# A change to a kernel

A Trainium2 kernel in raw Bass. Each change is traced through the code before it is run; then its result is given, and at the end why.

## The inputs

From the reference program:

~~~python
D_MODEL = 1024
BATCH = 1
SEQ = 1024
DEPTH = 1
MIX_WIDTH = D_MODEL
ATTN_WIDTH = MIX_WIDTH // 2
RET_WIDTH = MIX_WIDTH - ATTN_WIDTH
HEAD_DIM = 64
N_Q_HEADS = ATTN_WIDTH // HEAD_DIM
N_KV_HEADS = 2
GQA_GROUP = N_Q_HEADS // N_KV_HEADS
WINDOW = 128
BLOCK = 128
RET_HEADS = 4
RET_DK = RET_WIDTH // RET_HEADS
RET_DV = RET_WIDTH // RET_HEADS
CHUNK = 128
D_FF = 4 * D_MODEL
EPS = 1e-6
NEG_INF = -1e30
IN_SPLITS = (ATTN_WIDTH, N_KV_HEADS * HEAD_DIM, N_KV_HEADS * HEAD_DIM, RET_HEADS * RET_DK, RET_HEADS * RET_DK, RET_HEADS * RET_DV, RET_WIDTH)
IN_WIDTH = ATTN_WIDTH + 2 * N_KV_HEADS * HEAD_DIM + 2 * RET_HEADS * RET_DK + RET_HEADS * RET_DV + RET_WIDTH
kernel_name = 'hybrid_swa_sink_retention_adaln_block'
_drawn_inputs = setup_inputs
def setup_inputs(seed: int = 0) -> dict:
    key = jax.random.key(seed)
    ks = jax.random.split(key, 14)
    f32 = jnp.float32
    def normal(k, shape, scale):
        return jax.random.normal(k, shape, f32) * scale
    return {
        'x': normal(ks[0], (BATCH, SEQ, D_MODEL), 1.0),
        'c': normal(ks[1], (BATCH, D_MODEL), 1.0),
        'norm1_g': 1.0 + normal(ks[2], (DEPTH, D_MODEL), 0.05),
        'norm2_g': 1.0 + normal(ks[3], (DEPTH, D_MODEL), 0.05),
        'w_ada': normal(ks[4], (DEPTH, D_MODEL, 6 * D_MODEL), 0.5 * D_MODEL ** -0.5),
        'b_ada': normal(ks[5], (DEPTH, 6 * D_MODEL), 0.02),
        'w_in': normal(ks[6], (DEPTH, D_MODEL, IN_WIDTH), D_MODEL ** -0.5),
        'q_norm_g': 1.0 + normal(ks[7], (DEPTH, HEAD_DIM), 0.05),
        'k_norm_g': 1.0 + normal(ks[8], (DEPTH, HEAD_DIM), 0.05),
        'sinks': normal(ks[9], (DEPTH, N_Q_HEADS), 0.5),
        'ret_norm_g': 1.0 + normal(ks[10], (DEPTH, RET_WIDTH), 0.05),
        'w_out': normal(ks[11], (DEPTH, MIX_WIDTH, D_MODEL), MIX_WIDTH ** -0.5),
        'w_mlp1': normal(ks[12], (DEPTH, D_MODEL, D_FF), D_MODEL ** -0.5),
        'w_mlp2': normal(ks[13], (DEPTH, D_FF, D_MODEL), D_FF ** -0.5),
    }
def setup_inputs(seed=0):
    import zlib
    import numpy as np
    out = dict(_drawn_inputs(seed))
    spreads = {}
    factors = {'norm1_g': 3.787,
     'q_norm_g': 8.0,
     'k_norm_g': 8.0,
     'sinks': 200.0,
     'ret_norm_g': 7.364,
     'norm2_g': 8.0}
    for name, (base, spread) in spreads.items():
        noise = np.random.default_rng([zlib.crc32(name.encode()), seed]).standard_normal(out[name].shape)
        drawn = base * np.exp(spread * noise) if base else spread * noise
        out[name] = __import__('jax').numpy.asarray(drawn.astype(out[name].dtype))
    for name, factor in factors.items():
        out[name] = (out[name] * factor).astype(out[name].dtype)
    return out
~~~

## The kernel

This version passes the check below. Parts that the changes do not touch are left out, as marked.

~~~python
from contextlib import ExitStack
import concourse.bass as bass
from concourse import mybir
F32 = mybir.dt.float32
F32R = mybir.dt.float32r
ALU = mybir.AluOpType
ACT = mybir.ActivationFunctionType
AX_X = mybir.AxisListType.X
P = 128
D = 1024
S = 1024
KT = D // P
NB = S // P
HALF = 512
HEAD = 64
NQ, NKV = 8, 2
# ... lines 17 to 20 left out
IN_W = 2816
TK, TV, TQ, RQ, RK, RV, RG = 0, 1, 2, 6, 10, 14, 18
N_PROJ = IN_W // P
N_OUT = D // P
XS = 4
QUARTERS = 4
# ... lines 27 to 33 stand in the diff
C_ID, C_ONE, C_BLK, C_DIST, C_DEC, C_QDEC, C_KDEC = 0, 128, 256, 384, 640, 1152, 1664
C_CHUNK = 1668
C_W = 1672
# ... lines 37 to 54 left out
def hybrid_layer(nc, x, c, norm1_g, norm2_g, w_ada, b_ada, w_in, q_norm_g, k_norm_g, sinks,
                 ret_norm_g, w_out, w_mlp1, w_mlp2, consts, x_spill, out):
    ctx = ExitStack()
    with ctx:
        KB = 1024
        BASE = 16512
        ACTS, REG, WTS, TMP = BASE, BASE + 64 * KB, BASE + 160 * KB, BASE + 184 * KB
        def at(name, shape, off, dt=F32):
            return nc.alloc_sbuf_tensor_at(name, [P] + shape, dt, offset=off)
        act_hi = at("act_hi", [KT, S], ACTS, F32R)
        act_lo = at("act_lo", [KT, S], ACTS + 32 * KB, F32R)
        hn = at("hn", [KT, S], ACTS + 32 * KB)
        proj = at("proj", [N_PROJ, S], REG + 8 * KB)
        x1t = at("x1t", [KT, S], REG)
        hid_hi = at("hid_hi", [KT, S], REG + 32 * KB, F32R)
        hid_lo = at("hid_lo", [KT, S], REG + 64 * KB, F32R)
        w_raw = at("w_raw", [2, KT, P], WTS)
        w_hi = at("w_hi", [2, KT, P], WTS + 8 * KB, F32R)
        w_lo = at("w_lo", [2, KT, P], WTS + 16 * KB, F32R)
# ... lines 74 to 99 left out
        riq = at("riq", [2, HALF], TMPB + 8 * KB)
        pr = [at("pr0", [GQA, 2 * P], TMPB), at("pr1", [GQA, 2 * P], TMPB + 4 * KB)]
        prt = at("prt", [2, GQA * P], TMPB + 8 * KB)
        vnat = at("vnat", [NB, P], TMPB + 12 * KB)
        kdn = at("kdn", [RH, P], TMPB)
        rvn = at("rvn", [RH, P], TMPB + 2 * KB)
        inn = at("inn", [RH, P], TMPB + 4 * KB)
        qd = at("qd", [RH, P], TMPB + 6 * KB)
# ... lines 108 to 118 stand in the diff
        ost = at("ost", [NB, P], TMPB + 12 * KB)
        ps = ctx.enter_context(nc.psum_tensor("ps", [P, 8, HALF], F32))
        ident = cst[:, C_ID:C_ID + P]
# ... lines 122 to 124 left out
        HALVES = [slice(0, HALF), slice(HALF, S)]
# ... lines 126 to 131 left out
        def tokens(n):
            return slice(n * P, (n + 1) * P)
        def sem(name):
            return ctx.enter_context(nc.semaphore(name))
        s_cst, s_vrow, s_sink = sem("consts_loaded"), sem("vectors_loaded"), sem("sinks_loaded")
        s_c, s_id = sem("c_loaded"), sem("identity_loaded")
        s_xin = [sem(f"x_loaded_{n}") for n in range(NB)]
# ... lines 139 to 143 left out
        s_whi, s_wlo = sem("w_hi_ready"), sem("w_lo_ready")
        s_mmp, s_mma, s_mmb, s_mmm = (sem(n) for n in ("proj_done", "out_a_done", "out_b_done", "mlp_done"))
        s_evp, s_eva, s_evb, s_evm = (sem(n) for n in ("proj_stored", "out_a_added", "out_b_added", "mlp_evacuated"))
# ... lines 147 to 149 left out
        s_acc, s_adat, s_adar, s_ada = (sem("ada_partial_done"), sem("ada_turned"), sem("ada_banks_read"), sem("ada_ready"))
        s_hn, s_v1, s_hi1, s_act1, s_act1p = (sem("x_over_rms"), sem("modulated"), sem("modulated_hi"),
                                              sem("modulated_lo_by_vector"), sem("modulated_lo_by_pool"))
        s_dve = sem("vector_step")
        s_sqb, s_qss, s_sdq, s_riq, s_qn = (sem("qk_squares"), sem("qk_sums"), sem("qk_sd"), sem("qk_rms_inverse"),
# ... lines 155 to 159 left out
        s_pt, s_pe, s_pv, s_ao = (sem("probs_transposed"), sem("probs_t_ready"), sem("attention_done"),
                                  sem("attention_stored"))
        s_ahi, s_amix = sem("attention_hi"), sem("attention_split")
        s_rt, s_rvn, s_kdn = sem("ret_kv_transposed"), sem("ret_v_natural"), sem("ret_k_natural")
        s_in, s_inn, s_qd = sem("inner_done"), sem("inner_decayed"), sem("q_decayed")
        s_o, s_kv, s_st = sem("ret_out_done"), sem("ret_kv_done"), sem("state_ready")
        s_var, s_rsd, s_nmr, s_on = sem("ret_var"), sem("ret_sd"), sem("ret_norm_terms"), sem("ret_normed")
        s_ot, s_rvl, s_rhi, s_rmix = sem("ret_transposed"), sem("ret_gated"), sem("ret_hi"), sem("ret_split")
        s_sq2, s_sqa, s_ss2, s_sd2 = sem("x1_squares"), sem("x1_squares_summed"), sem("x1_sums"), sem("x1_sd")
# ... lines 169 to 172 left out
        def wait(eng, s, v):
            if not isinstance(v, int) or v > 0:
                eng.wait_ge(s, v)
# ... lines 176 to 185 stand in the diff
            return 2 if TQ <= t < TQ + GQA or T_A <= t < T_B else 1
        def loaded(t):
            return 16 * sum(n_loads(v) for v in range(t % 2, t + 1, 2))
        def k_tiles(t):
            return HK if isinstance(t, int) and T_A <= t < T_M else KT
        def pairs(eng, t0, n, step):
            assert t0 >= T_M and t0 + 2 * n < N_TILES
            with eng.Fori(0, n) as i:
                for s in range(2):
                    step(i * 2 + (t0 + s), s, i * 16 + loaded(t0 + s + 1))
        ACC1 = KT + 1
        NU = NB * NKV
        T_ATT = TQ + GQA
# ... lines 199 to 204 stand in the diff
        def _(sp):
            sp.dma_start(vrow[V_C:V_C + KT, :], c.rearrange("b (t p) -> (b t) p", p=P)).then_inc(s_c, 16)
            sp.dma_start(cst[:, 0:C_ONE], consts[:, 0:C_ONE]).then_inc(s_id, 16)
            for k in range(KT):
                for n in range(2 * k, min(2 * k + 2, NB)):
# ... lines 210 to 218 left out
            w_out_r = w_out[0][NQ * HEAD:, :].rearrange("(k p) n -> p k n", p=P)
            w1_k = w_mlp1[0].rearrange("(k p) n -> p k n", p=P)
            w2_k = w_mlp2[0].rearrange("(q k p) n -> p q k n", p=P, q=QUARTERS)
            def load(slot, src, ks=KT):
                sp.dma_start(w_raw[:, slot, 0:ks, :], src).then_inc(s_raw[slot], 16)
            for t in range(T_M):
                wait(sp, s_wlo, t - 1)
                if TQ <= t < TQ + GQA:
                    for g in range(NKV):
                        col = (t - TQ) * HEAD
                        sp.dma_start(w_raw[:, t % 2, :, g * HEAD:(g + 1) * HEAD],
                                     w_in_q[:, :, g, col:col + HEAD]).then_inc(s_raw[t % 2], 16)
                elif t < N_PROJ:
                    col = t * P if t >= RQ else NQ * HEAD + t * P
                    load(t % 2, w_in_k[:, :, col:col + P])
                elif t < T_B:
                    for g in range(NKV):
# ... lines 236 to 242 stand in the diff
                for first, src in ((T_M + q * 2 * KT, w1_k[:, :, q * D:(q + 1) * D]),
                                   (T_M + (q * 2 + 1) * KT, w2_k[:, q, :, :])):
                    with sp.Fori(0, KT // 2) as i:
                        for s in range(2):
                            sp.wait_ge(s_wlo, i * 2 + (first + s - 1))
                            load(s, src[:, :, bass.ds(i * 2 * P + s * P, P)])
        @block.gpsimd
        def _(pool):
            pool.dma_start(vrow[V_BADA:V_BADA + 48, :], b_ada.rearrange("l (t p) -> (l t) p", p=P)).then_inc(s_vrow, 16)
            pool.dma_start(vrow[V_N1:V_N1 + KT, :], norm1_g.rearrange("l (t p) -> (l t) p", p=P)).then_inc(s_vrow, 16)
            pool.dma_start(vrow[V_N2:V_N2 + KT, :], norm2_g.rearrange("l (t p) -> (l t) p", p=P)).then_inc(s_vrow, 16)
            pool.dma_start(vrow[V_RET:V_RET + RH, :], ret_norm_g.rearrange("l (t p) -> (l t) p", p=P)).then_inc(s_vrow, 16)
            for row, g in ((V_QG, q_norm_g), (V_KG, k_norm_g)):
# ... lines 256 to 261 stand in the diff
                pool.wait_ge(s_hi1, u + 1)
                pool.tensor_tensor(act_lo[:, k, cols], hn[:, k, cols], act_hi[:, k, cols].bitcast(F32),
                                   ALU.subtract).then_inc(s_act1p, 1)
            def load_ada2(u):
                j, k = divmod(u, KT)
# ... lines 267 to 270 left out
            pool.wait_ge(s_hnp, NB)
            pool.wait_ge(s_ssq, NB)
            load_ada2(0)
            load_ada2(1)
            pool.wait_ge(s_xt, NB)
# ... lines 276 to 278 left out
            def back(m):
                pool.dma_start(x1t[:, m, :], x_spill[m]).then_inc(s_back[m], 16)
# ... lines 281 to 288 left out
            def q_decayed(n):
                wait(pool, s_o, n)
                pool.tensor_tensor(qd[:, :, :], proj[:, RQ:RQ + RH, tokens(n)],
                                   cst[:, C_QDEC:C_QDEC + RH * P].rearrange("p (h n) -> p h n", h=RH),
                                   ALU.mult).then_inc(s_qd, 1)
            pool.wait_ge(s_evp, RQ + RH)
            pool.wait_ge(s_pt, NU)
            q_decayed(0)
            for m in range(4, KT):
                pool.wait_ge(s_amix, HK + m - 3)
# ... lines 299 to 301 left out
            for half in range(2):
                for m in range(KT):
                    u = half * KT + m
                    pool.wait_ge(s_sq2, u + 1)
                    if m:
                        pool.wait_ge(s_sqa, u)
                        pool.tensor_tensor(sqa[:, half, :], sqa[:, half, :], sq2[:, u % 2, :], ALU.add).then_inc(s_sqa, 1)
                    else:
                        pool.tensor_copy(sqa[:, half, :], sq2[:, u % 2, :]).then_inc(s_sqa, 1)
            out_t = out[0].rearrange("(b p) n -> p b n", p=P)
            with pool.Fori(0, KT) as m:
                pool.wait_ge(s_ost, m + 1)
                pool.dma_start(out_t[:, :, bass.ds(m * P, P)], ost[:, :, :]).then_inc(s_out, 16)
# ... lines 315 to 327 stand in the diff
            pe.transpose(ps[:, 6, 0:KT], vrow[V_C:V_C + KT, :], cst[0:KT, C_ID:C_ID + KT]).then_inc(s_vt, 1)
            for n in range(NB + 1):
                if n < NB:
                    pe.wait_ge(s_xin[n], 16)
                    wait(pe, s_xt, n - 1)
                    for k in range(KT):
                        tr = pe.transpose(ps[:, 2 * (n % 2) + k // 4, tokens(k % 4)], xin[:, n % XS, tokens(k)], ident)
                    tr.then_inc(s_xtp, 1)
                if n:
                    pe.wait_ge(s_diag, n)
                    wait(pe, s_hn, n - 2)
                    if n == 2:
                        pe.wait_ge(s_ct, 1)
                    for k in range(KT):
                        mm = pe.matmul(ps[:, 4 + 2 * ((n - 1) % 2) + k // 4, tokens(k % 4)],
                                       xin[:, (n - 1) % XS, tokens(k)], diag[:, n - 1, :], start=True, stop=True)
                    mm.then_inc(s_hnp, 1)
            pe.wait_ge(s_vrow, 16 * 8)
            pe.wait_ge(s_hn, NB)
# ... lines 347 to 356 left out
            def qk_sums(tile):
                i = 0 if tile == TK else tile - TQ + 1
                for half in range(2):
                    u = 2 * i + half
                    pe.wait_ge(s_sqb, u + 1)
                    wait(pe, s_sdq, u - 1)
                    pe.matmul(ps[:, 4 + half, :], blk, sqb[:, half, :], start=True, stop=True).then_inc(s_qss, 1)
# ... lines 364 to 368 left out
            def scores(u):
                n, g = divmod(u, NKV)
                rows = slice(g * HEAD, (g + 1) * HEAD)
                lo = 0 if n else P
                if u == 0:
                    pe.wait_ge(s_qn, 10)
                wait(pe, s_add, u)
                for p in range(GQA):
                    mm = pe.matmul(ps[:, 4 + p // 2, (p % 2) * 256 + lo:(p % 2) * 256 + 256],
                                   proj[rows, TQ + p, tokens(n)],
                                   proj[rows, TK, (n - 1) * P + lo:(n + 1) * P], start=True, stop=True)
                mm.then_inc(s_sc, 1)
            def probs_turn(u):
                blocks = (0, 1) if u >= NKV else (1,)
                pe.wait_ge(s_pn, u + 1)
                wait(pe, s_ao, u)
                pe.wait_ge(s_adar, 2 + sum(T_ATT + u + 1 >= t for t in ADA_TURN))
                for b in blocks:
                    for p in range(GQA):
                        tr = pe.transpose(ps[:, 6 + b, tokens(p)], pr[u % 2][:, p, b * P:(b + 1) * P], ident)
                tr.then_inc(s_pt, 1)
            def attend(u):
                n, g = divmod(u, NKV)
                pe.wait_ge(s_pe, u + 1)
                if u == 0:
                    pe.wait_ge(s_vn, 1)
                for b in ((0, 1) if n else (1,)):
# ... lines 396 to 419 stand in the diff
                pe.wait_ge(s_evp, t - 1)
                for half in range(2):
                    def before(k):
                        if (half, k) == (0, 5) and t <= T_ATT and t - 1 != TV:
                            qk_sums(t - 1)
                        if (half, k) == (0, 5) and t == TV + 2:
                            turn_v()
                        if (half, k) == (0, 4) and t in ADA_TURN:
                            j = ADA_TURN[t]
                            pe.wait_ge(s_acc, ACC1 + KT * (j + 1))
                            pe.wait_ge(s_vn, 1)
                            wait(pe, s_ao, u - 1)
                            ada_turn(j, 6)
                        if (half, k) == (1, 4) and u >= 1:
                            probs_turn(u - 1)
                    mm = chain(ps[:, 2 * slot + half, :], slot, act_hi, act_lo, HALVES[half], KT, 0, before)
                mm.then_inc(s_mmp, 1)
# ... lines 437 to 440 left out
            def ret_in(n):
                wait(pe, s_kdn, n)
                wait(pe, s_rvn, n)
                for h in range(RH):
                    pe.transpose(ps[:, 2, tokens(h)], proj[:, RK + h, tokens(n)], ident)
                for h in range(RH):
                    tr = pe.transpose(ps[:, 3, tokens(h)], proj[:, RV + h, tokens(n)], ident)
                tr.then_inc(s_rt, 1)
                wait(pe, s_inn, n)
                if n == 0:
                    pe.wait_ge(s_add, NU)
                for h in range(RH):
                    mm = pe.matmul(ps[:, 4, tokens(h)], proj[:, RK + h, tokens(n)], proj[:, RQ + h, tokens(n)],
                                   start=True, stop=True)
                mm.then_inc(s_in, 1)
            def ret_out(n):
                pe.wait_ge(s_kdn, n + 1)
                pe.wait_ge(s_rvn, n + 1)
                wait(pe, s_st, n)
                if n + 1 < NB:
                    for h in range(RH):
                        mm = pe.matmul(ps[:, 6, tokens(h)], kdn[:, h, :], rvn[:, h, :], start=True, stop=True)
                    mm.then_inc(s_kv, 1)
                pe.wait_ge(s_inn, n + 1)
                pe.wait_ge(s_qd, n + 1)
                wait(pe, s_on, n)
                for h in range(RH):
                    bank = ps[:, 5, tokens(h)]
                    mm = pe.matmul(bank, inn[:, h, :], rvn[:, h, :], start=True, stop=(n == 0))
                    if n:
                        mm = pe.matmul(bank, qd[:, h, :], st[n % 2][:, h, :], start=False, stop=True)
                mm.then_inc(s_o, 1)
            def ret_turn(n):
                pe.wait_ge(s_on, n + 1)
                wait(pe, s_rvl, n)
# ... lines 476 to 524 stand in the diff
                for half in range(2):
                    mm = chain(ps[:, 2 * slot + half, :], slot, hi, lo, HALVES[half], KT, 0,
                               (lambda k: before(half, k)) if before else None)
                mm.then_inc(s_mmm, 1)
            for half in range(2):
                for s in range(2):
                    def before(k):
                        if s == 0:
                            pe.wait_ge(s_act2, half * KT + k + 1)
                        if (half, s, k) == (0, 0, 5):
                            x1_sums(1)
# ... lines 536 to 542 stand in the diff
            for q in range(QUARTERS):
                t0 = T_M + q * 2 * KT
                with pe.Fori(1 if q == 0 else 0, KT // 2) as i:
                    for s in range(2):
                        product(i * 2 + (t0 + s), s, act_hi, act_lo)
# ... lines 548 to 554 left out
            def turn(m):
                pe.wait_ge(s_evm, m + (N_TILES - KT - T_M + 1))
                wait(pe, s_ost, m)
# ... lines 558 to 566 left out
        @block.scalar
        def _(act):
# ... lines 569 to 574 stand in the diff
                split_hi(t + 1, (t + 1) % 2, loaded(t + 1))
            act.wait_ge(s_vt, 1)
            act.activation(ct[:, :], ps[:, 6, 0:KT], ACT.Silu).then_inc(s_ct, 1)
            act.wait_ge(s_dve, 1)
            for n in range(NB + 1):
                if n < NB:
                    act.wait_ge(s_xin[n], 16)
                    wait(act, s_ssq, n - 1)
# ... lines 583 to 587 left out
                    act.activation(xt[:, :, tokens(n)], bank_pair(n % 2).rearrange("p (k n) -> p k n", k=KT),
                                   ACT.Copy).then_inc(s_xt, 1)
                if n:
                    act.wait_ge(s_hnp, n)
# ... lines 592 to 603 stand in the diff
                    u = 2 * i + half
                    act.wait_ge(s_qss, u + 1)
                    wait(act, s_riq, u - 1)
                    act.activation(sdq[:, half, :], ps[:, 4 + half, :], ACT.Sqrt, bias=eps[:, :],
                                   scale=1.0 / HEAD).then_inc(s_sdq, 1)
            def exps(u):
                i, lo = u % 2, 0 if u >= NKV else P
# ... lines 611 to 615 left out
            def probs_copy(u):
                b0 = 0 if u >= NKV else 1
                act.wait_ge(s_pt, u + 1)
                wait(act, s_pv, u)
                act.activation(prt[:, b0:, :], ps[:, 6 + b0:8, :], ACT.Copy).then_inc(s_pe, 1)
# ... lines 621 to 630 left out
            for t in range(N_PROJ):
# ... lines 632 to 651 left out
                if t < T_ATT and t != TV:
# ... lines 653 to 655 left out
                    for half in range(2):
                        act.activation(sqb[:, half, :], proj[:, t, HALVES[half]], ACT.Square).then_inc(s_sqb, 1)
# ... lines 658 to 661 left out
            def ret_v(n):
                act.wait_ge(s_rt, n + 1)
                wait(act, s_o, n)
                act.activation(flat(rvn[:, :, :]), ps[:, 3, :], ACT.Copy).then_inc(s_rvn, 1)
            def ret_hi(n):
                act.wait_ge(s_rvl, n + 1)
                act.activation(act_hi[:, HK:, tokens(n)], rvl[:, :, :], ACT.Copy).then_inc(s_rhi, 1)
            def ret_norm(n):
                act.wait_ge(s_var, n + 1)
                act.activation(rsd[:, :], mv[:, :, 1], ACT.Sqrt, bias=eps[:, :]).then_inc(s_rsd, 1)
                act.wait_ge(s_nmr, n + 1)
                wait(act, s_ot, n)
                for h in range(RH):
                    on = act.activation(onr[:, h, :], ps[:, 5, tokens(h)], ACT.Identity,
                                        bias=nmr[:, h:h + 1], scale=rri[:, h:h + 1])
                on.then_inc(s_on, 1)
            ret_v(0)
# ... lines 679 to 690 stand in the diff
                act.activation(sd2[:, half, :], ps[:, 4, :], ACT.Sqrt, bias=eps[:, :], scale=1.0 / D).then_inc(s_sd2, 1)
            def norm2_hi():
                half, k = divmod(unit[0], KT)
                act.wait_ge(s_h2, unit[0] + 1)
                act.activation(act_hi[:, k, HALVES[half]], ht2[:, unit[0] % 2, :], ACT.Identity,
                               bias=ada[:, 3 * KT + k:3 * KT + k + 1]).then_inc(s_hi2, 1)
# ... lines 697 to 707 stand in the diff
                act.activation(sq2[:, b % 2, :], x1t[:, m, HALVES[half]], ACT.Square).then_inc(s_sq2, 1)
                if b == N_OUT + 1:
# ... lines 710 to 716 stand in the diff
            def up(q):
                t0 = T_M + q * 2 * KT
                def step(t, slot, count):
                    split_hi(t + 1, 1 - slot, count, mlp=True)
                    relu_split(t, slot, t - t0, q)
                return step
            def relu_split(t, slot, m, q):
                act.wait_ge(s_mmm, t - (T_M - 1))
                wait(act, s_rsq, m + q * KT)
                act.activation(rel[:, :], bank_pair(slot), ACT.Relu).then_inc(s_evm, 1)
                act.wait_ge(s_rsq, m + (q * KT + 1))
                act.activation(tile_of(hid_hi, m), rsq[:, :], ACT.Copy).then_inc(s_hih, 1)
# ... lines 729 to 740 left out
            def stage(m):
                act.wait_ge(s_ftr, m + 1)
                wait(act, s_out, m * 16)
                act.activation(flat(ost[:, :, :]), flat(ps[:, 4:6, :]), ACT.Copy).then_inc(s_ost, 1)
# ... lines 745 to 756 left out
        def _(dve):
# ... lines 758 to 760 left out
                ins.then_inc(s_dve, 1)
                dve.wait_ge(s_dve, own[0])
# ... lines 763 to 768 stand in the diff
                split_lo(t + 1, (t + 1) % 2)
            link(dve.memset(eps[:, :], EPS))
# ... lines 771 to 783 left out
            for k in range(KT):
                for n in range(2 * k, min(2 * k + 2, NB)):
                    rms_diag(n)
                wait(dve, s_acc, k)
# ... lines 788 to 798 left out
            def ada_vector(j, bank, turned):
                dst = ada[:, j * KT:(j + 1) * KT]
                dve.wait_ge(s_adat, turned)
                dve.tensor_reduce(dst, ps[:, bank:bank + 2, :].rearrange("p b (m r) -> p (b m) r", r=P), AX_X,
                                  ALU.add).then_inc(s_adar, 1)
                dve.wait_ge(s_adar, turned)
# ... lines 805 to 813 left out
            def low1(u):
                half, k = divmod(u, KT)
                if u % 4 == 3:
                    return
                dve.wait_ge(s_hi1, u + 1)
# ... lines 819 to 833 stand in the diff
                gain = vec[:, V_KG:V_KG + 1] if tile == TK else qg8[:, 0:1]
                for half in range(2):
                    u = 2 * i + half
                    dve.wait_ge(s_sdq, u + 1)
                    wait(dve, s_qn, u - 1)
# ... lines 839 to 842 left out
            def bias_max(u):
                g, i, lo = u % NKV, u % 2, 0 if u >= NKV else P
                dve.wait_ge(s_sc, u + 1)
                wait(dve, s_pt, u - 1)
# ... lines 847 to 857 left out
            def normalise(u):
                i, lo = u % 2, 0 if u >= NKV else P
# ... lines 860 to 865 left out
            def attn_lo(half):
                for k in range(HK):
                    dve.wait_ge(s_ahi, half * HK + k + 1)
                    dve.tensor_tensor(act_lo[:, k, HALVES[half]], proj[:, TQ + k, HALVES[half]],
                                      act_hi[:, k, HALVES[half]].bitcast(F32), ALU.subtract).then_inc(s_amix, 1)
# ... lines 871 to 874 left out
            for t in range(N_PROJ):
                u = t - T_ATT
                a = ADA_OPS * (t - 1)
                if 0 <= a < 4 * KT:
                    ada_step2(a)
# ... lines 880 to 885 stand in the diff
                if t in ADA_TURN:
                    j = 2 + ADA_TURN[t]
# ... lines 888 to 895 stand in the diff
                dve.wait_ge(s_rt, n + 1)
                wait(dve, s_o, n)
                kdec = cst[:, C_KDEC:C_KDEC + RH].unsqueeze(2).broadcast_to([P, RH, P])
                dve.tensor_tensor(kdn[:, :, :], ps[:, 2, :].rearrange("p (h n) -> p h n", h=RH), kdec,
                                  ALU.mult).then_inc(s_kdn, 1)
            def ret_inner(n):
                dve.wait_ge(s_in, n + 1)
                dve.tensor_tensor(flat(inn[:, :, :]), ps[:, 4, :], cst[:, C_DEC:C_DEC + RH * P],
                                  ALU.mult).then_inc(s_inn, 1)
            def ret_state(n):
                dve.wait_ge(s_kv, n + 1)
                wait(dve, s_o, n)
                new, old = st[(n + 1) % 2], st[n % 2]
                if n == 0:
                    dve.tensor_copy(flat(new[:, :, :]), ps[:, 6, :]).then_inc(s_st, 1)
                    return
                dve.wait_ge(s_st, n)
                for h in range(RH):
                    sn = dve.scalar_tensor_tensor(out=new[:, h, :], in0=old[:, h, :],
                                                  scalar=cst[:, C_CHUNK + h:C_CHUNK + h + 1],
                                                  in1=ps[:, 6, tokens(h)], op0=ALU.mult, op1=ALU.add)
                sn.then_inc(s_st, 1)
            def ret_stats(n):
                dve.wait_ge(s_o, n + 1)
                for h in range(RH):
                    b = dve.bn_stats(bn[:, h, :], ps[:, 5, tokens(h)])
                link(b)
                wait(dve, s_on, n)
                for h in range(RH):
                    b = dve.bn_aggr(mv[:, h, :], bn[:, h, :])
                b.then_inc(s_var, 1)
            def ret_terms(n):
                dve.wait_ge(s_rsd, n + 1)
                dve.wait_ge(s_var, n + 1)
                link(dve.reciprocal(rri[:, :], rsd[:, :]))
                dve.scalar_tensor_tensor(out=nmr[:, :], in0=mv[:, :, 0], scalar=-1.0, in1=rri[:, :],
                                         op0=ALU.mult, op1=ALU.mult).then_inc(s_nmr, 1)
            def ret_gate(n):
                dve.wait_ge(s_ot, n + 1)
                wait(dve, s_rmix, n)
                dve.tensor_tensor(rvl[:, :, :], ps[:, 7, :].rearrange("p (h n) -> p h n", h=RH),
                                  proj[:, RG:RG + RH, tokens(n)], ALU.mult).then_inc(s_rvl, 1)
            def ret_lo(n):
# ... lines 939 to 977 stand in the diff
                dve.wait_ge(s_hi2, u + 1)
                dve.scalar_tensor_tensor(out=act_lo[:, k, HALVES[half]], in0=ht2[:, u % 2, :],
                                         scalar=ada[:, 3 * KT + k:3 * KT + k + 1],
                                         in1=act_hi[:, k, HALVES[half]].bitcast(F32), op0=ALU.add,
                                         op1=ALU.subtract).then_inc(s_act2, 1)
            def norm2_unit():
                u = unit[0]
                half, k = divmod(u, KT)
                if k == 0:
                    dve.wait_ge(s_sd2, half + 1)
                    link(dve.reciprocal(rinv2[:, half, :], sd2[:, half, :]))
                wait(dve, s_act2, u - 1)
                dve.scalar_tensor_tensor(out=ht2[:, u % 2, :], in0=x1t[:, k, HALVES[half]], scalar=a2[:, k:k + 1],
                                         in1=rinv2[:, half, :], op0=ALU.mult, op1=ALU.mult).then_inc(s_h2, 1)
                if k:
                    norm2_lo(u - 1)
# ... lines 994 to 1016 stand in the diff
            def square_split(t, m, q):
                dve.wait_ge(s_evm, t - (T_M - 1))
                wait(dve, s_hid, m + q * KT)
                dve.tensor_tensor(rsq[:, :], rel[:, :], rel[:, :], ALU.mult).then_inc(s_rsq, 1)
                dve.wait_ge(s_hih, m + (q * KT + 1))
                dve.tensor_tensor(tile_of(hid_lo, m), rsq[:, :], tile_of(hid_hi, m).bitcast(F32),
                                  ALU.subtract).then_inc(s_hid, 1)
# ... lines 1024 to 1029 left out
            def down(q):
                t1 = T_M + (q * 2 + 1) * KT
                def step(t, slot, count):
# ... lines 1033 to 1035 left out
                    dve.wait_ge(s_mmm, t - (T_M - 1))
                    if q == QUARTERS - 1:
                        wait(dve, s_ftr, m)
# ... lines 1039 to 1077 left out
~~~

## The check

Each version is built for the chip and then run in the instruction-level simulator with its race detector on. The run must end, and the outputs must be finite and agree with the reference within bounds. A version can fail by a data race, a semaphore race, a deadlock, NaN or inf, wrong values, a read of memory that it has not written, or a refusal by the build. The simulator fills memory that was never written with NaN and refuses most reads of bytes that still belong to an earlier tile. The race detector takes semaphore waits and drains, with what follows from them, as order. Queue order serves between TensorE's matmuls and transposes, except in the row-tile case below; on another engine it does not order a compute instruction's write after an earlier compute instruction's read, whatever the distance. It also counts as data races, when nothing orders them, two engines on one PSUM bank and 32-partition quadrant, reads included; two matmuls from different row tiles of one tiling mode into one bank and quadrant; and two Pool instructions in which different Q7 cores both read or both write the same 16 partitions, the cores being counted from each operand's start partition. A wait on an engine's compute instruction covers its earlier compute instructions. Most reads of SBUF or PSUM bytes last written under another tensor's name are refused, padding included.

## Change 1, to the kernel above

~~~diff
--- before.py
+++ after.py
@@ -27,7 +27,7 @@
 HK = KT // 2
 T_A = N_PROJ
 T_B = T_A + N_OUT
-T_M = T_B + 2 * N_OUT
+T_M = T_B + N_OUT
 N_TILES = T_M + QUARTERS * 2 * KT
 SLOPES = [2.0 ** (-8.0 * (h + 1) / NQ) for h in range(NQ)]
 MASKED = 1e33
@@ -108,11 +108,13 @@
         st = [at(f"st{i}", [RH, P], TMPB + (8 + 2 * i) * KB) for i in range(2)]
         onr = at("onr", [RH, P], TMPB + 12 * KB)
         rvl = at("rvl", [RH, P], TMPB + 14 * KB)
-        sq2 = at("sq2", [2, HALF], REG + 32 * KB)
-        sqa = at("sqa", [2, HALF], REG + 36 * KB)
-        sd2 = at("sd2", [2, HALF], REG + 40 * KB)
-        rinv2 = at("rinv2", [2, HALF], REG + 44 * KB)
-        ht2 = at("ht2", [2, HALF], REG + 48 * KB)
+        wo_hi = at("wo_hi", [N_OUT, HK, P], REG + 32 * KB, F32R)
+        wo_lo = at("wo_lo", [N_OUT, HK, P], REG + 48 * KB, F32R)
+        sq2 = at("sq2", [2, HALF], REG + 64 * KB)
+        sqa = at("sqa", [2, HALF], REG + 68 * KB)
+        sd2 = at("sd2", [2, HALF], REG + 72 * KB)
+        rinv2 = at("rinv2", [2, HALF], REG + 76 * KB)
+        ht2 = at("ht2", [2, HALF], REG + 80 * KB)
         rel = at("rel", [S], TMPB)
         rsq = at("rsq", [S], TMPB + 4 * KB)
         fin = at("fin", [S], TMPB + 8 * KB)
@@ -176,10 +178,8 @@
         def wait_used(eng, t, mlp=False):
             if mlp or (isinstance(t, int) and t >= T_M):
                 eng.wait_ge(s_mmm, t - (T_M - 1))
-            elif t >= T_B:
-                eng.wait_ge(s_mmb, t - T_B + 1)
             elif t >= T_A:
-                eng.wait_ge(s_mma, 2 * (t - T_A + 1))
+                eng.wait_ge(s_mma, 3 if t == T_A else 2 * min(t - T_A + 1, N_OUT))
             elif t >= 0:
                 eng.wait_ge(s_mmp, t + 1)
         def n_loads(t):
@@ -199,6 +199,7 @@
         ADA_OPS = 2
         ADA_TURN = {KT * (j + 1) // ADA_OPS + 1: j for j in range(4)}
         assert max(ADA_TURN) < RG and NU == N_PROJ - T_ATT
+        OUT_A = [(0, 0), (1, 0), (0, 1), (1, 1)] + [(m, half) for m in range(2, N_OUT) for half in range(2)]
         NORM2_UNITS = {N_OUT + 2: 1, N_OUT + 3: 2, N_OUT + 4: 1, N_OUT + 5: 1, N_OUT + 6: 1, N_OUT + 7: 2}
         assert sum(NORM2_UNITS.values()) == KT
         @block.sync
@@ -236,7 +237,7 @@
                         sp.dma_start(w_raw[g * HEAD:(g + 1) * HEAD, t % 2, 0:HK, :],
                                      w_out_q[g][:, :, tokens(t - T_A)]).then_inc(s_raw[t % 2], 16)
                 else:
-                    load(t % 2, w_out_r[:, :, tokens((t - T_B) % N_OUT)], HK)
+                    load(t % 2, w_out_r[:, :, tokens(t - T_B)], HK)
                 if t == 1:
                     sp.dma_start(cst[:, C_ONE:], consts[:, C_ONE:]).then_inc(s_cst, 16)
             for q in range(QUARTERS):
@@ -256,6 +257,10 @@
                 for half in range(2):
                     pool.dma_start(vrow[row:row + 1, half * HEAD:(half + 1) * HEAD], g).then_inc(s_vrow, 16)
             pool.dma_start(sink[:, :], sinks[0].partition_broadcast(P)).then_inc(s_sink, 16)
+            for t in range(2):
+                pool.wait_ge(s_whi, t + 1)
+                pool.tensor_tensor(w_lo[:, t, :, :], w_raw[:, t, :, :], w_hi[:, t, :, :].bitcast(F32),
+                                   ALU.subtract).then_inc(s_wlo, 1)
             for u in range(3, 2 * KT, 4):
                 half, k = divmod(u, KT)
                 cols = HALVES[half]
@@ -315,13 +320,16 @@
             pool.wait_ge(s_out, 16 * KT)
         @block.tensor
         def _(pe):
-            def chain(bank, slot, hi, lo, cols, ks, koff=0, before=None):
+            def passes(bank, wh, wl, hi, lo, first, last):
+                pe.matmul(bank, wh, hi, start=first, stop=False)
+                pe.matmul(bank, wh, lo, start=False, stop=False)
+                return pe.matmul(bank, wl, hi, start=False, stop=last)
+            def chain(bank, slot, hi, lo, cols, ks, koff=0, before=None, wh=w_hi, wl=w_lo):
                 for k in range(ks):
                     if before is not None:
                         before(k)
-                    pe.matmul(bank, w_hi[:, slot, k, :], hi[:, koff + k, cols], start=(k == 0), stop=False)
-                    pe.matmul(bank, w_hi[:, slot, k, :], lo[:, koff + k, cols], start=False, stop=False)
-                    mm = pe.matmul(bank, w_lo[:, slot, k, :], hi[:, koff + k, cols], start=False, stop=(k == ks - 1))
+                    mm = passes(bank, wh[:, slot, k, :], wl[:, slot, k, :], hi[:, koff + k, cols], lo[:, koff + k, cols],
+                                k == 0, k == ks - 1)
                 return mm
             pe.wait_ge(s_c, 16)
             pe.wait_ge(s_id, 16)
@@ -396,24 +404,26 @@
                     mm = pe.matmul(ps[g * HEAD:(g + 1) * HEAD, 6, :], vnat[:, n - 1 + b, g * HEAD:(g + 1) * HEAD],
                                    prt[:, b, :], start=(b == 0 or n == 0), stop=(b == 1))
                 mm.then_inc(s_pv, 1)
-            for half in range(2):
+            pe.wait_ge(s_wlo, 2)
+            pe.wait_ge(s_adar, 2)
+            def unit_there(un):
+                if un % 4 == 3:
+                    pe.wait_ge(s_act1p, un // 4 + 1)
+                else:
+                    pe.wait_ge(s_act1, un - un // 4 + 1)
+            for k in range(KT):
+                unit_there(k)
                 for t in range(2):
-                    def before(k):
-                        if t == 0:
-                            un = half * KT + k
-                            if un % 4 == 3:
-                                pe.wait_ge(s_act1p, un // 4 + 1)
-                            else:
-                                pe.wait_ge(s_act1, un - un // 4 + 1)
-                        if (half, t, k) == (1, 1, 7):
-                            pe.wait_ge(s_cst, 16)
-                            qk_sums(TK)
-                    if half == 0:
-                        pe.wait_ge(s_wlo, t + 1)
-                        pe.wait_ge(s_adar, 2)
-                    mm = chain(ps[:, 2 * t + half, :], t, act_hi, act_lo, HALVES[half], KT, 0, before)
-                    if half == 1:
-                        mm.then_inc(s_mmp, 1)
+                    passes(ps[:, 2 * t, :], w_hi[:, t, k, :], w_lo[:, t, k, :], act_hi[:, k, HALVES[0]],
+                           act_lo[:, k, HALVES[0]], k == 0, k == KT - 1)
+            for t in range(2):
+                def before(k):
+                    if t == 0:
+                        unit_there(KT + k)
+                    if (t, k) == (1, 7):
+                        pe.wait_ge(s_cst, 16)
+                        qk_sums(TK)
+                chain(ps[:, 2 * t + 1, :], t, act_hi, act_lo, HALVES[1], KT, 0, before).then_inc(s_mmp, 1)
             for t in range(2, N_PROJ):
                 slot, u = t % 2, t - T_ATT
                 pe.wait_ge(s_wlo, t + 1)
@@ -476,49 +486,54 @@
                 for h in range(RH):
                     tr = pe.transpose(ps[:, 7, tokens(h)], onr[:, h, :], ident)
                 tr.then_inc(s_ot, 1)
-            for m in range(N_OUT):
-                t = T_A + m
-                pe.wait_ge(s_wlo, t + 1)
-                for half in range(2):
-                    def before(k):
-                        if m == 0:
-                            pe.wait_ge(s_amix, half * HK + k + 1)
+            for i, (m, half) in enumerate(OUT_A):
+                if half == 0 or i < 4:
+                    pe.wait_ge(s_wlo, T_A + m + 1)
+                if i == 0:
+                    pe.wait_ge(s_evp, N_PROJ - 1)
+                wait(pe, s_eva, i - 1)
+                def before(k):
                     if m == 0:
-                        pe.wait_ge(s_evp, N_PROJ - 1)
-                    wait(pe, s_eva, 2 * m + half - 1)
-                    chain(ps[:, half, :], t % 2, act_hi, act_lo, HALVES[half], HK, 0, before).then_inc(s_mma, 1)
-                    if half == 0 and m == 0:
-                        pe.wait_ge(s_evp, N_PROJ)
-                        ret_in(0)
+                        pe.wait_ge(s_amix, half * HK + k + 1)
+                    if (i, k) == (1, 2):
                         probs_turn(NU - 1)
+                chain(ps[:, i % 2, :], m % 2, act_hi, act_lo, HALVES[half], HK, 0, before).then_inc(s_mma, 1)
+                if i == 0:
+                    pe.wait_ge(s_evp, N_PROJ)
+                    ret_in(0)
+                elif i % 2:
+                    n = (i + 1) // 2
+                    if n == 1:
                         attend(NU - 1)
-                    elif half == 0:
-                        if m >= 2:
-                            ret_turn(m - 2)
-                        ret_out(m - 1)
-                        ret_in(m)
+                        pe.wait_ge(s_ao, NU)
+                    if n >= 2:
+                        ret_turn(n - 2)
+                    ret_out(n - 1)
+                    if n < NB:
+                        ret_in(n)
             def x1_sums(half):
                 pe.wait_ge(s_sqa, (half + 1) * KT)
                 wait(pe, s_sd2, half)
                 pe.matmul(ps[:, 4, :], ones, sqa[:, half, :], start=True, stop=True).then_inc(s_ss2, 1)
             for b in range(2 * N_OUT):
-                t, half = T_B + b, b // N_OUT
-                pe.wait_ge(s_wlo, t + 1)
+                half, m = divmod(b, N_OUT)
+                if half == 0:
+                    pe.wait_ge(s_wlo, T_B + m + 1)
                 if b < 2:
                     pe.wait_ge(s_eva, 2 * N_OUT - 1 + b)
-                wait(pe, s_evb, b - 1)
+                elif b < 4:
+                    pe.wait_ge(s_kdn if b == 2 else s_rvn, NB)
+                wait(pe, s_evb, b - 3)
                 if b == 0:
                     pe.wait_ge(s_rmix, NB // 2)
                 if b == N_OUT:
                     pe.wait_ge(s_rmix, NB)
-                chain(ps[:, b % 2, :], t % 2, act_hi, act_lo, HALVES[half], HK, HK).then_inc(s_mmb, 1)
-                if b == 0:
-                    ret_turn(NB - 2)
-                    ret_out(NB - 1)
-                if b == 3:
+                def before(k):
+                    if (b, k) == (N_OUT + 1, 1):
+                        x1_sums(0)
+                chain(ps[:, b % 4, :], m, act_hi, act_lo, HALVES[half], HK, HK, before, wo_hi, wo_lo).then_inc(s_mmb, 1)
+                if b == 1:
                     ret_turn(NB - 1)
-                if b == N_OUT + 1:
-                    x1_sums(0)
             def product(t, slot, hi, lo, before=None):
                 pe.wait_ge(s_wlo, t + 1)
                 pe.wait_ge(s_evm, t - (T_M + 1))
@@ -536,7 +551,9 @@
                     if half == 0:
                         pe.wait_ge(s_wlo, T_M + s + 1)
                         if s == 0:
-                            pe.wait_ge(s_evb, 2 * N_OUT)
+                            pe.wait_ge(s_evb, 2 * N_OUT - 3)
+                    if (half, s) == (0, 1):
+                        pe.wait_ge(s_evb, 2 * N_OUT)
                     mm = chain(ps[:, 2 * s + half, :], s, act_hi, act_lo, HALVES[half], KT, 0, before)
                     if half == 1:
                         mm.then_inc(s_mmm, 1)
@@ -569,6 +586,9 @@
             def split_hi(t, slot, count, mlp=False):
                 ks = k_tiles(t)
                 act.wait_ge(s_raw[slot], count)
+                if isinstance(t, int) and T_B <= t < T_M:
+                    act.activation(wo_hi[:, t - T_B, :, :], w_raw[:, slot, 0:ks, :], ACT.Copy).then_inc(s_whi, 1)
+                    return
                 wait_used(act, t - 2, mlp)
                 act.activation(w_hi[:, slot, 0:ks, :], w_raw[:, slot, 0:ks, :], ACT.Copy).then_inc(s_whi, 1)
             def split_next(t):
@@ -592,12 +612,11 @@
                     act.activation(hn[:, :, tokens(n - 1)],
                                    bank_pair(2 + (n - 1) % 2).rearrange("p (k n) -> p k n", k=KT), ACT.Copy).then_inc(s_hn, 1)
             split_next(-1)
+            split_next(0)
             for u in range(2 * KT):
                 half, k = divmod(u, KT)
                 act.wait_ge(s_v1, u + 1)
                 act.activation(act_hi[:, k, HALVES[half]], hn[:, k, HALVES[half]], ACT.Copy).then_inc(s_hi1, 1)
-                if u == 3:
-                    split_next(0)
             def qk_sd(tile):
                 i = 0 if tile == TK else tile - TQ + 1
                 for half in range(2):
@@ -679,12 +698,18 @@
             probs_copy(NU - 1)
             attn_store(NU - 1)
             attn_hi(1)
-            for m in range(1, N_OUT):
-                split_next(T_A + m)
-                if m >= 2:
-                    ret_hi(m - 2)
-                ret_v(m)
-                ret_norm(m - 1)
+            for n in range(1, NB + 1):
+                if n < N_OUT - 1:
+                    split_next(T_A + n)
+                if n >= 2:
+                    ret_hi(n - 2)
+                if n < NB:
+                    ret_v(n)
+                if n == N_OUT - 1:
+                    act.wait_ge(s_in, NB)
+                    act.wait_ge(s_qd, NB)
+                    split_next(T_A + n)
+                ret_norm(n - 1)
             unit = [0]
             def norm2_sd(half):
                 act.wait_ge(s_ss2, half + 1)
@@ -697,11 +722,9 @@
                 unit[0] += 1
             for b in range(2 * N_OUT):
                 half, m = divmod(b, N_OUT)
-                split_next(T_B + b)
-                if b == 0:
-                    ret_hi(NB - 2)
-                    ret_norm(NB - 1)
-                if b == 3:
+                if b <= N_OUT or b == 2 * N_OUT - 1:
+                    split_next(T_B + min(b, N_OUT))
+                if b == 1:
                     ret_hi(NB - 1)
                 act.wait_ge(s_evb, b + 1)
                 wait(act, s_sqa, b - 1)
@@ -710,7 +733,6 @@
                     norm2_sd(0)
                 for _ in range(NORM2_UNITS.get(b, 0)):
                     norm2_hi()
-            split_next(T_M)
             norm2_sd(1)
             for _ in range(KT):
                 norm2_hi()
@@ -763,6 +785,11 @@
             def split_lo(t, slot):
                 ks = k_tiles(t)
                 dve.wait_ge(s_whi, t + 1)
+                if isinstance(t, int) and T_B <= t < T_M:
+                    m = t - T_B
+                    dve.tensor_tensor(wo_lo[:, m, :, :], w_raw[:, slot, 0:ks, :], wo_hi[:, m, :, :].bitcast(F32),
+                                      ALU.subtract).then_inc(s_wlo, 1)
+                    return
                 dve.tensor_tensor(w_lo[:, slot, 0:ks, :], w_raw[:, slot, 0:ks, :], w_hi[:, slot, 0:ks, :].bitcast(F32),
                                   ALU.subtract).then_inc(s_wlo, 1)
             def split_next(t):
@@ -819,15 +846,12 @@
                 dve.tensor_tensor(act_lo[:, k, HALVES[half]], hn[:, k, HALVES[half]],
                                   act_hi[:, k, HALVES[half]].bitcast(F32), ALU.subtract).then_inc(s_act1, 1)
             dve.wait_ge(s_hn, NB)
-            split_next(-1)
             for u in range(2 * KT):
                 half, k = divmod(u, KT)
                 dve.tensor_scalar(hn[:, k, HALVES[half]], hn[:, k, HALVES[half]], a1[:, k:k + 1], ada[:, k:k + 1],
                                   ALU.mult, ALU.add).then_inc(s_v1, 1)
                 if u:
                     low1(u - 1)
-                if u == KT:
-                    split_next(0)
             low1(2 * KT - 1)
             def qk_norm(tile):
                 i = 0 if tile == TK else tile - TQ + 1
@@ -880,6 +904,7 @@
                 if u >= 1:
                     normalise(u - 1)
                 if t:
+                    dve.wait_ge(s_wlo, 2)
                     split_next(t)
                 if 0 < t <= T_ATT and t - 1 != TV:
                     qk_norm(t - 1)
@@ -888,8 +913,6 @@
                     ada_vector(j, 6, j + 1)
                 if 0 <= a < 4 * KT:
                     ada_step2(a + 1)
-                if t == N_PROJ - 1:
-                    attn_lo(0)
                 if u >= 0:
                     bias_max(u)
             def ret_k(n):
@@ -939,39 +962,47 @@
                 dve.wait_ge(s_rhi, n + 1)
                 dve.tensor_tensor(act_lo[:, HK:, tokens(n)], rvl[:, :, :], act_hi[:, HK:, tokens(n)].bitcast(F32),
                                   ALU.subtract).then_inc(s_rmix, 1)
-            def add_a(m, half):
+            def add_a(i):
+                m, half = OUT_A[i]
                 if half == 0:
                     dve.wait_ge(s_back[m], 16)
-                dve.wait_ge(s_mma, 2 * m + half + 1)
-                dve.scalar_tensor_tensor(out=x1t[:, m, HALVES[half]], in0=ps[:, half, :],
+                dve.wait_ge(s_mma, i + 1)
+                dve.scalar_tensor_tensor(out=x1t[:, m, HALVES[half]], in0=ps[:, i % 2, :],
                                          scalar=ada[:, 2 * KT + m:2 * KT + m + 1], in1=x1t[:, m, HALVES[half]],
                                          op0=ALU.mult, op1=ALU.add).then_inc(s_eva, 1)
+            split_next(T_A)
+            attn_lo(0)
             normalise(NU - 1)
-            split_next(T_A)
-            add_a(0, 0)
+            add_a(0)
             ret_k(0)
             dve.wait_ge(s_pt, NU)
             ret_inner(0)
+            add_a(1)
             attn_lo(1)
             dve.wait_ge(s_evp, N_PROJ)
             for h in range(RH):
                 dve.tensor_scalar(proj[:, RG + h, :], proj[:, RG + h, :], vec[:, V_RET + h:V_RET + h + 1], None,
                                   ALU.mult).then_inc(s_gate, 1)
-            add_a(0, 1)
             dve.wait_ge(s_gate, RH)
-            for m in range(1, N_OUT):
-                split_next(T_A + m)
-                add_a(m, 0)
-                if m >= 2:
-                    ret_gate(m - 2)
-                ret_state(m - 1)
-                ret_stats(m - 1)
-                if m >= 2:
-                    ret_lo(m - 2)
-                ret_k(m)
-                ret_inner(m)
-                ret_terms(m - 1)
-                add_a(m, 1)
+            for n in range(1, NB + 1):
+                if n < N_OUT - 1:
+                    split_next(T_A + n)
+                if n >= 2:
+                    ret_gate(n - 2)
+                if n < NB:
+                    ret_state(n - 1)
+                ret_stats(n - 1)
+                if n >= 2:
+                    ret_lo(n - 2)
+                if n < NB:
+                    add_a(2 * n)
+                    ret_k(n)
+                    ret_inner(n)
+                ret_terms(n - 1)
+                if n == N_OUT - 1:
+                    split_next(T_A + n)
+                if n < NB:
+                    add_a(2 * n + 1)
             unit = [0]
             def norm2_lo(u):
                 half, k = divmod(u, KT)
@@ -994,23 +1025,18 @@
                 unit[0] += 1
             for b in range(2 * N_OUT):
                 half, m = divmod(b, N_OUT)
-                split_next(T_B + b)
-                if b == 0:
-                    ret_gate(NB - 2)
-                    ret_stats(NB - 1)
-                    ret_lo(NB - 2)
-                    ret_terms(NB - 1)
+                if b <= N_OUT or b == 2 * N_OUT - 1:
+                    split_next(T_B + min(b, N_OUT))
                 dve.wait_ge(s_mmb, b + 1)
-                dve.scalar_tensor_tensor(out=x1t[:, m, HALVES[half]], in0=ps[:, b % 2, :],
+                dve.scalar_tensor_tensor(out=x1t[:, m, HALVES[half]], in0=ps[:, b % 4, :],
                                          scalar=ada[:, 2 * KT + m:2 * KT + m + 1], in1=x1t[:, m, HALVES[half]],
                                          op0=ALU.mult, op1=ALU.add).then_inc(s_evb, 1)
-                if b == 3:
+                if b == 1:
                     ret_gate(NB - 1)
                     ret_lo(NB - 1)
                 for _ in range(NORM2_UNITS.get(b, 0)):
                     norm2_unit()
             norm2_lo(KT - 1)
-            split_next(T_M)
             for _ in range(KT):
                 norm2_unit()
             norm2_lo(2 * KT - 1)
~~~

### Trace

**Step 1. Hunks in order.**
- `T_M = T_B + N_OUT`: T_A=22, T_B=30, T_M=38.
- New `wo_hi` at REG+32..48 KB and `wo_lo` at REG+48..64; `sq2`, `sqa`, `sd2`, `rinv2`, `ht2` move to REG+64..84.
- `wait_used`: s_mma thresholds 3, 4, ..., 16.
- `OUT_A` order added; SP loads the second w_out half once.
- Pool splits tiles 0 and 1 (s_whi, s_wlo).
- PE: `passes`/`chain`; first two tiles interleaved over banks 0 and 2.
- PE out_a on banks i%2, out_b on banks b%4; MLP start waits s_evb 13, then 16.
- ACT and DVE: `split_hi`/`split_lo` branch for T_B..T_M-1, and reordered retention and split calls.

**Step 2. Space.** `proj` tile j lies at REG+8+4j KB. `wo_hi` covers tiles 6..9 (RQ) and `wo_lo` tiles 10..13 (RK). `sq2` to `rinv2` cover RV (14..17), and `ht2` covers RG tile 18. Can `wo_hi` overwrite RQ too soon? ACT runs `act.wait_ge(s_in, NB)` and `act.wait_ge(s_qd, NB)` before `split_next(T_A + 7)`, which covers PE's inner matmuls and Pool's last read. DVE writes `wo_lo` after `dve.wait_ge(s_whi, t + 1)`, which follows those waits. RV's last readers are the transposes ahead of s_in=8 in PE order. `ht2` is written from b=10; `ret_gate(7)`'s read goes through s_rvl 8, ACT, and s_rhi 8 back to DVE. All covered.

**Step 3. hid_lo over the moved buffers.** `hid_lo` tile 0 overlays `sq2`. Its write follows s_mmm of T_M, whose chain follows `x1_sums(1)` (s_sqa 16) and the s_act2 waits. ACT's `ht2` reads pass through s_hi2. No gap.

**Step 4. Pool split.** Tiles 0 and 1: s_whi 1 and 2 come from ACT's `split_next(-1)`, `split_next(0)`. Pool's next wait, s_hi1, already needed ACT past that place, so no new cycle. DVE has `dve.wait_ge(s_wlo, 2)` before tile 2, so the increments from two engines are ordered. The two inputs and the output are in SBUF, legal for Pool. What else may lie over w_hi slot 1 that early is in lines left out.

**Step 5. Out_a start.** DVE: tile 23 split, `attn_lo(0)`, `normalise(15)`, `add_a(0)`, `ret_k(0)`, wait s_pt 16, `ret_inner(0)`, `add_a(1)`. PE i=0 needs s_wlo 23, s_evp 21 (tile 20 out of banks 0 and 1) and s_amix 1..4; then `ret_in(0)`. i=1 needs s_wlo 24 and turns unit 15 at k=2, which meets s_pt 16. `attend(15)` needs s_pe from ACT, after `ret_v(0)`. Bank 6 is reused only after `pe.wait_ge(s_ao, NU)`. i=2 needs s_eva 1 and s_amix 5..8 from `attn_lo(1)`, which follows `add_a(1)`. No cycle. The issue point of `back(1)` is left out.

**Step 6. Out_a weights and middle.** Tile 24 replaces slot 0 after s_mma 3, that is i=0 and i=2, both uses of m=0. Tile 25 waits for 4. For m=7, tile 29 waits for 2·6=12 and is split at n=6, before PE i=14 asks for s_wlo 30. At n=7 ACT waits for s_in 8: PE after i=13 runs `ret_out(6)` and `ret_in(7)`, needing s_inn 7, st 6, on 6, all from earlier trips. At n=8 PE does `ret_turn(6)`, `ret_out(7)`. The chain advances.

**Step 7. Out_b banks.** b=0 waits s_eva 15 (i=14 read bank 0), b=1 waits 16, b=2 waits s_kdn 8, b=3 waits s_rvn 8, and b=4 waits s_evb 1. Bank 4 for `x1_sums(0)` was read under s_inn 8, already waited for in `ret_out(7)`. These hold. At the MLP, slot 0 uses banks 0 and 1: s_evb 13 and 14 release them. Does `pe.wait_ge(s_evb, 2 * N_OUT - 3)` = 13 cover bank 1? Bank 0 was last used at b=12, released by 13. Bank 1 (b=13, s_evb 14) is first written at half 1, after the s_evb 16 wait of (0, 1). Covered.

**Step 8. Split calls in the out_b loop.** Both engines have `if b <= N_OUT or b == 2 * N_OUT - 1: split_next(T_B + min(b, N_OUT))`, and `split_next(t)` handles tile t+1:
- b=0: tile 31; b=6: tile 37; b=7: tile 38 = T_M.
- b=8: `split_next(38)`: tile 39 = T_M+1.
- b=15: min(15, 8)=8, `split_next(38)`: tile 39 again.

Does a guard skip the repeat? ACT's helper is `split_hi(t + 1, (t + 1) % 2, loaded(t + 1))`, and `split_hi` on 39 waits s_raw[1] at the count already reached and s_mma 16, then writes w_hi slot 1 and increments s_whi. DVE repeats `split_lo` likewise. None skips it. The removed trailing `split_next(T_M)` accounts for one call, not two.

**Step 9. Consequence.** After b=8, s_wlo = 40. SP in its MLP `Fori` waits s_wlo `i * 2 + (first + s - 1)`; for tile 41 (i=1, s=1, first=38) that is 2+38=40, met after the b=8 split. SP then issues `load(1, ...)` for tile 41 into w_raw slot 1. ACT's b=15 `w_hi[:, slot...] <- w_raw[:, slot...]` and DVE's subtraction read the same 4 KB per partition. Does s_raw hold them? ACT waits only for `loaded(39)`, already reached before tile 41's load, and SP waits for nothing from b=15. The DMA write and these reads are unordered. The DMA is free to start seven trips earlier.

**Step 10. Later counts.** The extra increments leave s_whi and s_wlo one ahead. For tile 40, DVE's `dve.wait_ge(s_whi, t + 1)` asks for 41; s_whi is 41 after the second split of tile 39, so DVE may read w_hi slot 0 before ACT has written tile 40. PE's s_wlo waits and SP's loads run one tile early too. More races, and likely stale weights. Extra increments alone do not block anyone, so a hang is not what these lines point to.

**Step 11. Weighing.** Up to b=8 the traced waits close. The repeated split of tile 39 at b=15 races with tile 41's load on every schedule, since no wait joins them; the offset counts add races in the MLP. Wrong values would follow, but the race detector should report first. The forecast is a data race on w_raw slot 1.

Verdict before the run: it fails with a data race (chance of passing: 4 in 100).

### Result

The version failed with a data race.

~~~text
RaceCondition: Single-core race (core 0)
READ(w_raw_56) without proper synchronization with prior op WRITE(w_raw_56) that updates raw_loaded_1 to 432, but this READ only waited on raw_loaded_1 >= 416. The prior op is SDMA packets on HWDGE queue of SP (qSPDynamicHW) engines 0,1,2,3,4,5,6,7,8,9,10,11,12,13,14,15 (#72 on engine 0).
Prior Instruction I-266 :  SP DMACopy out=[dt.float32@w_raw_56_set+1024:[[2048, 128], [128, 8], [1, 128]], R64[SP_bcreg0_lo:SP_bcreg0_hi]] in=[dt.float32@in_w_mlp1_dram_set:R[SP_tmp_264][[4096, 128], [524288, 8], [1, 128]], R64[SP_bcreg0_lo:SP_bcreg0_hi]] queue=qSPDynamicHW mode=Copy oob_is_err=True cce_op=AluOpType.bypass single_packet=False ant_dge_precooked=True  update:S[raw_loaded_1]+=16
Current Instruction I-6734 : DVE TensorTensor wait:S[w_hi_ready]>=40 out=[dt.float32r@w_lo_58_set+1024:[[2048, 128], [1, 1024]]] in=[dt.float32@w_raw_56_set+1024:[[2048, 128], [1, 1024]], dt.float32@w_hi_57_set+1024:[[2048, 128], [1, 1024]]] op=AluOpType.subtract  update:S[w_lo_ready]++1
~~~

## Trying a fix

Steps 8 and 9 found this: `b <= N_OUT` and `b == 2 * N_OUT - 1` both split tile 39. The message's DVE read, at w_hi_ready 40 and raw_loaded_1 416, fits the repeat; 432 is SP's load of tile 41. Both engines must split tile 39 once.

~~~diff
--- before.py
+++ after.py
@@ -723,5 +723,5 @@
             for b in range(2 * N_OUT):
                 half, m = divmod(b, N_OUT)
-                if b <= N_OUT or b == 2 * N_OUT - 1:
+                if b < N_OUT or b == 2 * N_OUT - 1:
                     split_next(T_B + min(b, N_OUT))
                 if b == 1:
@@ -1026,5 +1026,5 @@
             for b in range(2 * N_OUT):
                 half, m = divmod(b, N_OUT)
-                if b <= N_OUT or b == 2 * N_OUT - 1:
+                if b < N_OUT or b == 2 * N_OUT - 1:
                     split_next(T_B + min(b, N_OUT))
                 dve.wait_ge(s_mmb, b + 1)
~~~

Tiles 31 to 38 are split at b=0 to 7 and tile 39 once, at b=15. `s_wlo` then reaches 40 only after the last read of tile 39's raw weights, so SP's load of tile 41 is ordered, and the MLP counts match again. PE asks for 40 only at slot 1, and the b=15 split waits for nothing later, so no cycle appears. The remaining risk is a fault in the MLP's left-out lines that the race hid. Chance of passing: 90 in 100.

The patched version passed the check.

The run confirms that a single split of tile 39, at b=15 on ACT and DVE, removes the reported race and that the MLP ends with right values in the simulator; the patched version was not run on a chip. It cures the fault and keeps the stored weights, the four banks and the reordered splits. It gives up only the split of tile 39 at b=8, another place where the one call could stand. Neither hunk was tested alone.

## Why change 1 failed

The deciding rule is the code's own protocol: one `s_wlo` increment per tile frees a raw slot for the load two tiles later, so each tile may be split only once per engine. Before the change, `split_next(T_B + b)` took a new tile on every trip, and the trailing `split_next(T_M)` took the last one once.

A chip would be harmed too: the late split can read tile 41's bytes as tile 39's weights, since no wait holds that load back until the late split has read.

The trace in hindsight. Step 8 decided it by listing the trips b=8 and b=15, and step 9 tied them to SP's wait; both hold. The result settles the question in step 8 whether a guard skips the repeat: none does. Step 10's second fault, counts of `s_whi` and `s_wlo` one ahead in the MLP, follows from the code, but no run shows it; the patched version lacks it because the repeat is gone. Step 4 left slot 1's early neighbours, and step 5 the place of `back(1)`, to left-out lines; the patched version keeps both arrangements and passed in the simulator.

To carry over. When a change cuts or clamps a prefetch loop whose semaphores count one increment per tile, list the tile number for every trip, clamped and special last trips included, and check that each tile raises each of those semaphores exactly once, whichever engine does it (here Pool raises `s_wlo` for tiles 0 and 1 and DVE for the rest), before trusting the later thresholds.
